# A change to a kernel

A Trainium2 kernel in raw Bass. Each change is traced through the code before it is run; then its result is given, and at the end why.

## The inputs

From the reference program:

~~~python
D_MODEL = 1024
BATCH = 1
SEQ = 256
DEPTH = 1
MEM_LEN = 256
MOBA_HEADS = 8
MOBA_HEAD_DIM = 64
MOBA_BLOCK = 256
MOBA_TOPK = 3
MOBA_Q_CHUNK = 32
RET_HEADS = 4
RET_QK_DIM = 128
RET_V_DIM = 128
RET_CHUNK = 128
ROPE_BASE = 10000.0
MEM_HEADS = 4
MEM_HEAD_DIM = 128
REL_BUCKETS = 32
REL_MAX_DIST = 2048
D_FF = 2816
CONV_WIDTH = 3
EPS = 1e-6
NEG_INF = -1e30
MOBA_W = MOBA_HEADS * MOBA_HEAD_DIM
RET_QK_W = RET_HEADS * RET_QK_DIM
RET_V_W = RET_HEADS * RET_V_DIM
MEM_W = MEM_HEADS * MEM_HEAD_DIM
IN_SIZES = (MOBA_W, MOBA_W, MOBA_W, RET_QK_W, RET_QK_W, RET_V_W, RET_V_W, MEM_W, D_MODEL, D_MODEL, D_MODEL)
IN_SPLIT_AT = tuple(int(s) for s in np.cumsum(IN_SIZES)[:-1])
D_IN = int(sum(IN_SIZES))
DEPTH_2 = 2
CHUNK = 64
RMS_EPS = 1e-6
M_HEADS = 4
M_HEAD_DIM = D_MODEL // 4
M_WIDTH = M_HEADS * M_HEAD_DIM
CONV_K = 4
P_GROUPS = 4
P_WINDOWS = (2, 4, 8, 16)
P_GROUP_DIM = D_MODEL // 4
P_WIDTH = P_GROUPS * P_GROUP_DIM
A_OUT_IN = M_WIDTH + P_WIDTH
C_HEADS = 8
def setup_inputs(seed=0):
    out = dict(first_inputs(seed))
    for name, value in second_inputs(seed + 1).items():
        if name != "x":
            out[name + "_2"] = value
    return out
def setup_inputs(seed=0):
    import zlib
    import numpy as np
    out = dict(_drawn_inputs(seed))
    spreads = {}
    factors = {'g_mix': 2.688,
     'ret_gn_gain': 5.795,
     'g_mem': 8.0,
     'g_ffn': 2.864,
     'conv_b': 2.73,
     'a_conv_b_2': 4.038,
     'a_head_norm_g_2': 7.662,
     'a_skip_2': 8.0,
     'c_norm_g_2': 8.0,
     'c_q_norm_g_2': 8.0,
     'c_kv_norm_g_2': 8.0,
     'c_qn_g_2': 8.0,
     'c_kn_g_2': 8.0}
    for name, (base, spread) in spreads.items():
        noise = np.random.default_rng([zlib.crc32(name.encode()), seed]).standard_normal(out[name].shape)
        drawn = base * np.exp(spread * noise) if base else spread * noise
        out[name] = jnp.asarray(drawn.astype(out[name].dtype))
    for name, factor in factors.items():
        out[name] = (out[name] * factor).astype(out[name].dtype)
    return out
~~~

## The kernel

This version passes the check below. Parts that the changes do not touch are left out, as marked.

~~~python
from contextlib import ExitStack
import numpy as np
import concourse.bass as bass
from concourse import mybir
F32 = mybir.dt.float32
F32R = mybir.dt.float32r
I32 = mybir.dt.int32
ALU = mybir.AluOpType
ACT = mybir.ActivationFunctionType
AX = mybir.AxisListType.X
P = 128
D = 1024
S = 256
T = S // P
# ... lines 15 to 22 left out
MOBA_H, RET_H, MEM_H, ML_H, MLA_H = 8, 4, 4, 4, 8
TRI = 384
# ... lines 25 to 36 left out
    at, first, chunks = 0, {}, []
# ... lines 38 to 74 left out
                  ("qn_pe", 64), ("kn_pe", 64), ("b_i", 1), ("b_f", 1)]:
    PCOL[_name] = (_n, _w)
    _n += _w
NPAR = _n
MOBA0, RET0, MEM0 = 10, 18, 22
ML0 = p0("aout")
CQ_STEP = p0("ukv") + 1
SCALED = {"mem": 0, "mix": 1, "ckv": p0("cu") + 3, "cq": p0("ukv")}
RS = {"mem": 1, "mix": 2, "ml": 3, "mla": 4, "ckv": 5, "cq": 6}
HALF = {"mix": 0, "ml": 1, "mla": 2}
KT = {"wout": 0, "down": 1, "aout": 4}
RES = {"wout": 0, "down": 4, "aout": 8}
HS = {"ffn": 0, "final": 1, "ml": 2, "mla": 3}
TURNED_FROM = {"ffn": "wout", "ml": "down", "mla": "aout"}
SUMS = ["mem", "mix", "ffn", "final", "ml", "mla", "ckv", "cq"]
CU = {"ckv": (0, 256), "pe": (256, 320), "cq": (320, 704)}
CUW = (320, 384)
Z0 = p0("cz")
def piece_of(e):
    return Z0 + (e + 2) // 2
def head_at(n):
    for kind, start, count in (("moba", MOBA0, MOBA_H), ("ret", RET0, RET_H), ("mem", MEM0, MEM_H)):
# ... lines 97 to 104 stand in the diff
    return JOBS.index((kind, h))
SMAX = [j for j in range(len(JOBS)) if JOBS[j][0] != "ret"]
TURNED = [j for j in range(len(JOBS)) if JOBS[j][0] != "moba" or JOBS[j][1] % 2 == 0]
def program(nc, ins, out):
    ctx = ExitStack()
    with ctx:
        def sb(name, shape, dt=F32):
            return ctx.enter_context(nc.sbuf_tensor(name, shape, dt))
        def sem(name):
            return ctx.enter_context(nc.semaphore(name))
        def overlay(size, *groups):
            made = []
            for group in groups:
                with ExitStack() as own:
                    made.append([own.enter_context(nc.sbuf_tensor(*g)) for g in group])
            sb(f"overlay_{groups[0][0][0]}", [P, size // 4], F32)
            return made
        raw = sb("raw", [P, RING, PIECE])
        whi = sb("whi", [P, RING, PIECE], F32R)
        wlo = sb("wlo", [P, RING, PIECE], F32R)
        [[x0hi, x0lo], [_x0, xt], [u_up], [v_ml]] = overlay(
            16384, [("x0hi", [P, KB, S], F32R), ("x0lo", [P, KB, S], F32R)],
# ... lines 127 to 137 left out
            57344,
            [("tok", [P, 14, T, 512], F32)],
            [("hthi", [P, FB, S], F32R), ("htlo", [P, FB, S], F32R),
             ("gbuf", [P, 2, 2, S], F32), ("ubuf", [P, 2, 2, S], F32), ("gfin", [P, D], F32)],
            [("ybhi", [P, KB, S], F32R), ("yblo", [P, KB, S], F32R), ("om", [P, T, D], F32),
             ("xmhi", [P, KB, S], F32R), ("xmlo", [P, KB, S], F32R), ("zm", [P, KB, S], F32),
             ("xc", [P, KB, S], F32)],
            [("f1", [P, PIECE], F32), ("f2", [P, PIECE], F32), ("f3", [P, PIECE], F32),
             ("q_ml", [P, KB, S], F32), ("k_ml", [P, KB, S], F32)],
            [("f4", [P, PIECE], F32), ("f5", [P, PIECE], F32), ("f6", [P, PIECE], F32),
             ("xp", [P, T, D], F32), ("zp", [P, KB, S], F32)],
            [("cz", [P, T, D], F32), ("qn_c", [P, T, MLA_H, P], F32), ("qp_c", [P, T, MLA_H, 64], F32),
             ("kn_c", [P, T, MLA_H, P], F32), ("v_c", [P, T, MLA_H, P], F32), ("kpe", [P, T, MLA_H, 64], F32),
             ("cu", [P, T, 704], F32), ("cqhi", [P, 5, S], F32R), ("cqlo", [P, 5, S], F32R)],
            [("f7", [P, PIECE], F32), ("f8", [P, PIECE], F32), ("f9", [P, PIECE // 2], F32),
             ("f10", [P, PIECE], F32), ("f11", [P, PIECE], F32), ("f12", [P, PIECE // 2], F32),
             ("ohi", [P, MLA_H, S], F32R), ("olo", [P, MLA_H, S], F32R)])
        xres = sb("xres", [P, T, D])
        [[xn], [qk_t, prob]] = overlay(
            8192, [("xn", [P, T, D], F32)],
            [("qk_t", [P, 2, 512], F32), ("prob", [P, 2, 512], F32)])
        prob_t = sb("prob_t", [P, 2, 512])
# ... lines 160 to 166 stand in the diff
             ("csin", [P, T, 32], F32), ("ccos", [P, T, 32], F32), ("ang", [P, 2, T, 32], F32),
             ("kpr", [P, T, 64], F32)])
        ident = sb("ident", [P, P])
# ... lines 170 to 176 stand in the diff
        hs = sb("hs", [P, 4, T, 2])
        rrow = sb("rrow", [P, S])
        rs_a = sb("rs_a", [P, 2, 16])
        junk = sb("junk", [P, S])
        nmax = sb("nmax", [P, 4, T])
        psumr = sb("psumr", [P, 4, T])
        rsum = sb("rsum", [P, T])
        bn = sb("bn", [P, T, 6])
        mv = sb("mv", [P, T, 2])
        wgate = sb("wgate", [P, KB, 8])
        wghi = sb("wghi", [P, KB, 8], F32R)
        wglo = sb("wglo", [P, KB, 8], F32R)
        gcol = sb("gcol", [P, 2, T, 4])
        posi = sb("posi", [P, T], I32)
        posf = sb("posf", [P, T])
        kss = sb("kss", [P, 2, T, MLA_H])
# ... lines 193 to 199 stand in the diff
        A = [ctx.enter_context(nc.psum_tensor(f"head{i}", [P, 512], F32)) for i in range(4)]
        s_piece = [sem(f"piece_loaded{i}") for i in range(RING)]
        s_hi = sem("hi_ready")
        s_lo = sem("lo_ready")
        s_mm = sem("piece_multiplied")
        s_part = sem("chunk_in_piece_multiplied")
        s_emptied = {"act": sem("chunk_emptied_by_act"), "dve": sem("chunk_emptied_by_dve"),
                     "res": sem("residual_added")}
        s_res = s_emptied["res"]
        s_kt, s_hg, s_diag, s_rm, s_rrow, s_tap, s_tapx, s_zd = (sem(n) for n in (
            "first_tokens_multiplied", "final_gain_applied", "diagonal_ready", "row_multiplied", "row_tile_ready",
            "conv_taps_done", "xm_taps_done", "gated_by_tanh"))
        s_act = sem("act_own_order")
        s_dve = sem("dve_own_order")
        s_pool = sem("pool_own_order")
        s_x, s_par, s_mem, s_c1, s_c2, s_gfin, s_pos, s_rel = (sem(n) for n in (
            "x_loaded", "params_loaded", "mem_loaded", "consts1_loaded", "consts2_loaded",
            "gfin_loaded", "positions_loaded", "rel_loaded"))
        s_memt, s_xt, s_inhi, s_inlo, s_hi0, s_lo0 = (sem(n) for n in (
            "mem_columns_loaded", "x_columns_loaded", "inputs_hi", "inputs_lo", "first_half_hi", "first_half_lo"))
# ... lines 220 to 228 stand in the diff
        s_rot, s_ident, s_half = sem("rotated"), sem("ident_loaded"), sem("halves_ready")
        s_tanh, s_cv, s_gelu, s_h, s_hhi, s_hlo = (sem(n) for n in (
            "tanh_ready", "conv_last_tap", "gelu_ready", "ffn_hidden", "ffn_hidden_hi", "ffn_hidden_lo"))
        s_conv, s_fhi = sem("conv_ready"), sem("form_hi_ready")
        s_gh, s_gl, s_gm, s_gg, s_gt, s_gr, s_gx, s_gct, s_gcol = (sem(n) for n in (
            "gate_weights_hi", "gate_weights_lo", "gates_multiplied", "gates_scaled", "gates_shifted",
            "gate_rows", "gate_rows_act", "gate_cols_turned", "gate_cols"))
        s_xmlo, s_silu, s_xclo, s_mixm, s_mixhi, s_mixlo, s_yb, s_ybhi, s_yblo = (sem(n) for n in (
            "xm_lo", "xc_tanh", "xc_lo", "pool_mixed", "mix_hi", "mix_lo", "yb_ready", "yb_hi", "yb_lo"))
        s_mo, s_mw, s_mx, s_mp, s_mden, s_mss, s_mn, s_mt, s_mya, s_myhi, s_mylo = (sem(n) for n in (
            "ml_scored", "ml_w", "ml_exp", "ml_probs", "ml_denominator", "ml_squares", "ml_normed", "ml_turned",
            "ya_ready", "ya_hi", "ya_lo"))
        s_sin, s_ang = sem("sines_ready"), sem("angles_ready")
        s_csq, s_csqr, s_cpe, s_crk, s_ckpe, s_ckn = (sem(n) for n in (
            "mla_squared", "mla_squares_read", "mla_pe_ready", "mla_k_rstd", "mla_k_pe_ready", "mla_k_scaled"))
        s_rs = sem("rstd_ready")
        s_ot, s_ohi, s_olo, s_cz, s_co, s_out = (sem(n) for n in (
            "mla_o_turned", "mla_o_hi", "mla_o_lo", "mla_z_multiplied", "mla_out_multiplied", "out_ready"))
        s_lpt = sem("mla_pe_turned")
        s_lt, s_ltq, s_ltp, s_ls, s_lse, s_lx, s_lp, s_lpe, s_lo_, s_ln = (sem(n) for n in (
            "mla_turned", "mla_qk_copied", "mla_pe_copied", "mla_scored", "mla_biased", "mla_probs",
            "mla_probs_turned", "mla_probs_copied", "mla_weighed", "mla_done"))
        s_gat = sem("gate_weights_loaded")
        s_rc = sem("rotary_loaded")
        s_zero = sem("zeros_ready")
        s_hm = sem("ml_h_gated")
# ... lines 255 to 260 stand in the diff
            return par[:, a:a + 1]
        hc = lambda i: half[:, i:i + 1]
        def wait_chunk(eng, c):
            _, _, piece, part = CHUNKS[c]
            if part is None:
                eng.wait_ge(s_mm, piece + 1)
            else:
                eng.wait_ge(s_part, part)
        def chunk_free(eng, c):
            if c >= 0:
                eng.wait_ge(s_emptied[CHUNKS[c][0]], CHUNKS[c][1])
        def bank(c, t=0):
            return G[2 * (c % 2) + t]
        def fills(name):
            base, kb = TURN[name]
            return base, (kb + 1) // 2, kb
        DEST = {"ya": (x1hi, x1lo, 0),
                "yr": (x1hi, x1lo, 4), "ym": (x0hi, x0lo, 4), "merged": (x0hi, x0lo, 0),
                "ffn": (x1hi, x1lo, 0), "ml": (x0hi, x0lo, 0), "mla": (x0hi, x0lo, 0),
                "ckv": (cqhi, cqlo, 0), "cq": (cqhi, cqlo, 2)}
        GAIN = {"ffn": "g_ffn", "ml": "a_norm", "mla": "c_norm",
                "ckv": "ckv_norm", "cq": "cq_norm"}
        def gain(name, kb):
# ... lines 284 to 349 left out
        def _(pe):
            mm = nc.tensor.matmul
            def passes(o, xh, xl, wh, wl, start, stop):
                mm(o, xh, wh, start=start, stop=False)
                mm(o, xh, wl, start=False, stop=False)
                return mm(o, xl, wh, start=False, stop=stop)
            def passes_t(o, xh, xl, wh, wl, start, stop):
                mm(o, wh, xh, start=start, stop=False)
                mm(o, wh, xl, start=False, stop=False)
                return mm(o, wl, xh, start=False, stop=stop)
# ... lines 360 to 379 left out
            def turn(name, which, ts=(0, 1)):
                base, n, kbs = fills(name)
                for i in which:
# ... lines 383 to 387 left out
                    if name == "ya":
                        pe.wait_ge(s_jn, job("moba", MOBA_H - 1) + 1)
# ... lines 390 to 413 left out
            def row_tile(n):
                pe.wait_ge(s_diag, n)
                for t in range(T):
                    i = mm(A[0][:, t * P:t * P + P], ones[:, :], junk[:, t * P:t * P + P], start=True, stop=True)
# ... lines 418 to 483 left out
                        for b in range(2):
                            i = half_block(p, n, b, kb)
                    i.then_inc(s_mm, 1)
            def half_block(p, n, b, kb):
                r = (p + n) % RING
                ws = slice(b * P + kb * 2 * P, b * P + kb * 2 * P + P)
                return passes_t(bank(c0("up") + n)[:, b * S:b * S + S], x1hi[:, kb, :], x1lo[:, kb, :],
                                whi[:, r, ws], wlo[:, r, ws], kb == 0 and b == 0, kb == KB - 1 and b == 1)
            def head_turn(p):
                if head_at(p) is None:
                    return
                kind, h = head_at(p)
                j = job(kind, h)
                if j not in TURNED:
                    return
                n = TURNED.index(j)
                if kind == "moba" and h == 0:
                    chunk_free(pe, c0("qkv") + 2)
                if kind == "ret" and h == 0:
                    pe.wait_ge(s_rot, 1)
                if kind == "mem" and h == 0:
                    chunk_free(pe, c0("qkv") + 7)
# ... lines 506 to 512 stand in the diff
                for i, s_ in enumerate((qs, ks)):
                    for t in range(T):
                        ins_ = nc.tensor.transpose(A[0][:, i * S + t * P:i * S + t * P + P],
                                                   tok[:, s_, t, c], ident[:, :])
                ins_.then_inc(s_jt, 1)
            def turned_buf(j):
                n = max(i for i, m in enumerate(TURNED) if m <= j)
                return n, qk_t[:, n % 2, :]
            def head_score(p):
                if head_at(p - 1) is None:
                    return
                kind, h = head_at(p - 1)
                j = job(kind, h)
                n, qk = turned_buf(j)
                pe.wait_ge(s_jte, n + 1)
                if j >= 1:
                    pe.wait_ge(s_jse, j)
                if kind == "moba":
                    rows_ = slice((h % 2) * 64, (h % 2) * 64 + 64)
                    mm(A[1][:, 0:P], qk[rows_, 0:P], qk[rows_, S:S + P], start=True, stop=True)
                    i = mm(A[1][:, P:P + S], qk[rows_, P:S], qk[rows_, S:2 * S], start=True, stop=True)
                elif kind == "ret":
                    mm(A[1][:, 0:S], qk[:, S:S + P], qk[:, 0:S], start=True, stop=True)
                    i = mm(A[1][:, S:S + P], qk[:, S + P:2 * S], qk[:, P:S], start=True, stop=True)
                else:
                    for t in range(T):
                        i = mm(A[1][:, t * S:t * S + S], qk[:, t * P:t * P + P], qk[:, S:2 * S],
# ... lines 540 to 554 left out
                    ins_ = nc.tensor.transpose(A[2][:, i * P:i * P + P], prob[:, j % 2, col:col + P],
                                               ident[:, :])
                ins_.then_inc(s_jp, 1)
            def head_weigh(p):
                if head_at(p - 3) is None:
                    return
                kind, h = head_at(p - 3)
                j = job(kind, h)
                if j >= 1:
                    pe.wait_ge(s_jn, j)
                if kind == "ret":
                    pe.wait_ge(s_jse, j + 1)
                    chunk_free(pe, c0("qkv") + 5)
                    src = [(0, 0, 0), (1, 0, P), (1, 1, 2 * P)]
                    buf, vs, w = prob[:, j % 2, :], 5, P
                else:
                    pe.wait_ge(s_jpe, SMAX.index(j) + 1)
                    src = [(t, k, i * P) for i, (t, k, _) in enumerate(prob_blocks(kind))]
                    buf = prob_t[:, SMAX.index(j) % 2, :]
                    vs, w = (2, 64) if kind == "moba" else (9, P)
                for i, (t, k, col) in enumerate(src):
                    last = mm(A[3][:, t * P:t * P + w], buf[:, col:col + P],
# ... lines 577 to 590 stand in the diff
                    i = passes_t(A[1][0:8, 0:S], x0hi[:, kb, :], x0lo[:, kb, :],
                                 wghi[:, kb, :], wglo[:, kb, :], kb == 0, kb == KB - 1)
                i.then_inc(s_gm, 1)
            def gate_shift():
                pe.wait_ge(s_gg, 1)
                mm(A[1][0:4, S:2 * S], ident[0:8, 4:8], rows[0:8, 0, :], start=True, stop=True).then_inc(s_gt, 1)
            def gate_cols():
                pe.wait_ge(s_gx, 3)
                pe.wait_ge(s_gr, 2)
                for g, row in enumerate((1, 3)):
                    for t in range(T):
                        i = nc.tensor.transpose(A[1][:, (g * T + t) * 4:(g * T + t) * 4 + 4],
                                                rows[0:4, row, t * P:t * P + P], ident[0:4, 0:4])
                i.then_inc(s_gct, 1)
            def pool_mix(p):
                b = p - (p0("pool") - 3)
                if not 0 <= b < 4:
                    return
                if b == 0:
                    pe.wait_ge(s_c2, 80)
                    chunk_free(pe, c0("xp") + 1)
                if b >= 2:
                    pe.wait_ge(s_mixlo, b - 1)
                for j in range(2):
                    cb = 2 * b + j
                    for st in range(T):
                        i = mm(A[2 + b % 2][:, j * S:j * S + S], xp[:, st, cb * P:cb * P + P],
                               poolb[:, cb // 2, st, :], start=st == 0, stop=st == T - 1)
                i.then_inc(s_mixm, 1)
            def ml_weigh(h):
                pe.wait_ge(s_mp, h + 1)
                for t in range(T):
                    for i, st in enumerate(range(t + 1)):
                        col = t * P if st == 0 else S
                        mm(A[3][:, t * S:t * S + S], prob[:, h % 2, col:col + P],
                           v_ml[:, st, h * S:h * S + S], start=i == 0, stop=st == t)
                for t in range(T):
                    for i, st in enumerate(range(t + 1)):
                        col = t * P if st == 0 else S
                        last = mm(A[0][:, 400 + t:401 + t], prob[:, h % 2, col:col + P], ones[:, 0:1],
                                  start=i == 0, stop=st == t)
                return last
            def ml_score(h):
                chunk_free(pe, c0("wk") + h)
                for st in range(T):
                    o = A[1][:, 0:S] if st == 0 else A[1][:, S:S + P]
                    qs = slice(0, S) if st == 0 else slice(P, S)
                    for d in range(2):
                        i = mm(o, k_ml[:, 2 * h + d, st * P:st * P + P], q_ml[:, 2 * h + d, qs],
                               start=d == 0, stop=d == 1)
                return mm(A[0][:, 0:S], sel[0:4, h, :], rows[0:4, 2, :], start=True, stop=True)
# ... lines 642 to 695 left out
            def mla_score(h):
# ... lines 697 to 702 left out
                for t, (o, kw) in enumerate((((0), P), ((P), S))):
                    mm(A[1][:, o:o + kw], qk[:, t * P:t * P + P], qk[:, S:S + kw], start=True, stop=False)
                    i = mm(A[1][:, o:o + kw], pt[rows_, t * P:t * P + P], pt[rows_, S:S + kw],
# ... lines 706 to 717 left out
            def mla_weigh(h):
# ... lines 719 to 721 left out
                for i, (t, k) in enumerate(((0, 0), (1, 0), (1, 1))):
                    last = mm(A[3][:, t * P:t * P + P], prob_t[:, h % 2, i * P:i * P + P],
# ... lines 724 to 776 left out
                    if 2 <= e < MLA_H + 2:
                        mla_prob_turn(e - 2)
                    if 1 <= e < MLA_H + 1:
                        mla_score(e - 1)
                    if e < MLA_H:
                        mla_turn(e)
                    if e < 2:
                        mla_pe_turn(2 * e)
                        mla_pe_turn(2 * e + 1)
                    if e < 6:
                        z_unit(e)
                    else:
                        out_unit(e)
            def first_piece():
                for half in range(2):
                    pe.wait_ge(*((s_lo0, 1) if half == 0 else (s_lo, 1)))
                    for t in range(T):
                        ts = slice(t * P, t * P + P)
                        for kb in (2 * half, 2 * half + 1):
                            pe.wait_ge(s_inlo, kb // 2 + 1)
                            ws = slice(kb * 512, kb * 512 + 512)
                            i = passes(bank(0, t)[:, :], x1hi[:, kb, ts], x1lo[:, kb, ts], whi[:, 0, ws],
                                       wlo[:, 0, ws], kb == 0, False)
# ... lines 800 to 807 stand in the diff
                head_turn(p)
                ml_step(p)
                for name, which in turn_steps(p):
                    turn(name, which)
                if p == p0("xp") + 3:
                    row_tile(2)
                    gate_logits()
                if p == p0("xp") + 5:
                    gate_shift()
                if p == p0("xp") + 9:
                    gate_cols()
                pool_mix(p)
                for name, of in (("wout", "merged"), ("xp", "ml"), ("cu", "mla")):
                    if p == p0(name):
                        pe.wait_ge(s_tlo, fills(of)[0] + 2)
                    if p == p0(name) + 1:
                        turn(of, (2, 3))
                    if p == p0(name) + 2:
                        pe.wait_ge(s_tlo, fills(of)[0] + 4)
                for name, of in (("ukv", "ckv"), ("uq", "cq")):
                    if p == p0(name):
                        pe.wait_ge(s_tlo, sum(fills(of)[:2]))
                if p in (p0("up") + 1, p0("down") + 10, p0("aout") + 7):
# ... lines 831 to 839 left out
                if name in CROSSED:
                    mid = {p0("wout") + 3: lambda: turn("ffn", (0, 1)),
                           p0("cu") + 3: lambda: turn("ckv", (0,))}.get(p)
# ... lines 843 to 935 left out
        def _(act):
            count = [0]
            def order(i):
                count[0] += 1
                i.then_inc(s_act, 1)
                act.wait_ge(s_act, count[0])
            def split(p):
# ... lines 943 to 947 left out
                nc.scalar.copy(whi[:, p % RING, :], raw[:, p % RING, :]).then_inc(s_hi, 1)
# ... lines 949 to 979 left out
            def row_copy(n):
                act.wait_ge(s_rm, n)
                nc.scalar.copy(rrow[:, :], A[0][:, 0:S]).then_inc(s_rrow, 1)
# ... lines 983 to 1039 left out
                        act.wait_ge(s_xt, 16)
                    for kb in (2 * i, 2 * i + 1):
                        last = nc.scalar.activation(hi[:, kb, :], src[:, kb, :], ACT.Copy, scale=pcol(col, kb))
                    last.then_inc(s_inhi, 1)
            def split_first():
                act.wait_ge(s_piece[0], 16)
                nc.scalar.copy(whi[:, 0, 0:D], raw[:, 0, 0:D]).then_inc(s_hi0, 1)
                nc.scalar.copy(whi[:, 0, D:PIECE], raw[:, 0, D:PIECE]).then_inc(s_hi, 1)
            def turn_hi(name, which):
                base, _, kbs = fills(name)
                hi, _, d0 = DEST[name]
                act.wait_ge(s_mm, FREE[name])
                for i in which:
                    if i == 2 and name in FREE_2:
                        act.wait_ge(s_mm, FREE_2[name])
                    act.wait_ge(s_turn, base + i + 1)
                    b, m = turn_bank(name, i), min(2, kbs - 2 * i)
                    if isinstance(gain(name, 0), float):
                        last = nc.scalar.activation(
                            hi[:, d0 + 2 * i:d0 + 2 * i + 2, :].rearrange("p k s -> p (k s)"), b[:, :],
                            ACT.Copy, scale=gain(name, 0))
                    else:
                        for j in range(m):
# ... lines 1063 to 1073 stand in the diff
                    n = SMAX.index(j)
                    w = len((0, 1, 2, 3) if JOBS[j][0] == "mem" else (0, 1, 2)) * P
                    act.wait_ge(s_jp, n + 1)
                    nc.scalar.copy(prob_t[:, n % 2, 0:w], A[2][:, 0:w]).then_inc(s_jpe, 1)
                if head_at(p - 1) and head_at(p - 1)[0] != "ret":
                    kind, h = head_at(p - 1)
                    j = job(kind, h)
                    n = SMAX.index(j)
                    act.wait_ge(s_jse, j + 1)
                    spans = ((0, S), (S, 2 * S)) if kind == "mem" else ((0, P), (P, TRI))
                    for t, (a, b) in enumerate(spans):
                        i = nc.scalar.activation(prob[:, j % 2, a:b], prob[:, j % 2, a:b], ACT.Exp,
                                                 bias=nmax[:, n % 4, t:t + 1], scale=1.0,
                                                 accum_out=psumr[:, n % 4, t:t + 1])
                    i.then_inc(s_jx, 1)
            def ml_act(p):
                e = p - ML0
                if 0 <= e < ML_H:
                    act.wait_ge(s_mw, e + 1)
                    w = prob_t[:, e % 2, :]
                    nc.scalar.activation(w[:, 0:S], w[:, 0:S], ACT.Exp, bias=gcol[:, 0, 0, e:e + 1], scale=1.0)
                    nc.scalar.activation(w[:, S:TRI], w[:, S:TRI], ACT.Exp,
                                         bias=gcol[:, 0, 1, e:e + 1], scale=1.0).then_inc(s_mx, 1)
# ... lines 1097 to 1106 left out
                for h in {3: (0,), 4: (1,), 5: (2, 3)}.get(e, ()):
# ... lines 1108 to 1127 left out
            def gates_act(p):
# ... lines 1129 to 1137 left out
                if q == 9:
                    act.wait_ge(s_gct, 1)
                    nc.scalar.copy(gcol[:, :, :, :].rearrange("p a t h -> p (a t h)"),
# ... lines 1141 to 1179 left out
            def mla_tail():
# ... lines 1181 to 1184 left out
                for e in range(14):
# ... lines 1186 to 1189 left out
                    if 2 <= e < MLA_H + 2:
                        act.wait_ge(s_lp, e - 1)
                        nc.scalar.copy(prob_t[:, e % 2, 0:TRI], A[2][:, 0:TRI]).then_inc(s_lpe, 1)
                    if e in (2, 6):
                        z_tanh((e - 2) // 4)
                    if 1 <= e < MLA_H + 1:
                        h = e - 1
                        act.wait_ge(s_lse, h + 1)
                        for t, (a, b) in enumerate(((0, P), (P, TRI))):
# ... lines 1199 to 1202 left out
                    if e < 2:
                        for k in (2 * e, 2 * e + 1):
                            act.wait_ge(s_lpt, k + 1)
                            nc.scalar.copy(pe_q[:, k, :], A[3 - k % 2][:, :]).then_inc(s_ltp, 1)
                    k_scale(e + 2)
            def empty(p, late):
                for c, (owner, number, end, part) in enumerate(CHUNKS):
# ... lines 1210 to 1221 left out
                    if name in ("memkv", "qkv", "z"):
# ... lines 1223 to 1235 left out
                        if name == "z" and n == 4:
                            act.wait_ge(s_jo, MOBA_H)
# ... lines 1238 to 1254 left out
                    elif name == "xm":
# ... lines 1256 to 1259 left out
                        nc.scalar.copy(xmhi[:, 2 * n:2 * n + 2, :].rearrange("p k s -> p (k s)"),
# ... lines 1261 to 1280 left out
                    elif name == "wv":
                        for t in range(T):
                            done = nc.scalar.copy(v_ml[:, t, n * 512:n * 512 + 512], bank(c, t)[:, :])
# ... lines 1284 to 1303 left out
                    elif name == "ukv":
                        if n == 0:
                            act.wait_ge(s_rs, RS["ckv"])
                        dst = (kn_c, kn_c, v_c, v_c)[n][:, :, 4 * (n % 2):4 * (n % 2) + 4, :]
                        for t in range(T):
                            done = nc.scalar.activation(dst[:, t].rearrange("p h d -> p (h d)"), bank(c, t)[:, :],
                                                        ACT.Copy, scale=rs_col("ckv", t))
                    if owner == "act":
                        done.then_inc(s_emptied["act"], 1)
            act.wait_ge(s_par, 16)
            input_hi("mem", (0, 1))
            act.dma_start(relb[0:32, :], ins["rel_bias"]).then_inc(s_rel, 16)
            act.dma_start(onehot[:, :], ins["onehot"]).then_inc(s_c1, 16)
            split_first()
            act.dma_start(xres[:, :, :].rearrange("p t d -> p (t d)"), ins["x"]).then_inc(s_x, 16)
            act.dma_start(decay[:, :, :].rearrange("p h n -> p (h n)"), ins["decay"]).then_inc(s_c1, 16)
            act.dma_start(rcos[:, :, :].rearrange("p t n -> p (t n)"), ins["rcos"]).then_inc(s_rc, 16)
            act.dma_start(rsin[:, :, :].rearrange("p t n -> p (t n)"), ins["rsin"]).then_inc(s_rc, 16)
            act.dma_start(wgate[:, :, :].rearrange("p k g -> p (k g)"), ins["wgate"]).then_inc(s_gat, 16)
            act.dma_start(posi[:, :], ins["positions"]).then_inc(s_pos, 16)
            input_hi("mem", (2, 3))
            split(1)
            for p in range(Z0):
# ... lines 1327 to 1334 stand in the diff
                if p == 2:
                    input_hi("mix", range(4))
                if p == 20:
                    act.wait_ge(s_gat, 16)
                    nc.scalar.copy(wghi[:, :, :], wgate[:, :, :]).then_inc(s_gh, 1)
                if p == p0("aout") + 4:
                    mla_angles()
                boundary(p)
                for name, step in SCALED.items():
                    if step == p:
                        squares(name)
                for name, which in turn_steps(p):
                    turn_hi(name, which)
                if p == p0("up"):
                    act.dma_start(gfin[:, :], ins["gfin"]).then_inc(s_gfin, 16)
                    for dst, src in ((poolb[:, :, :, :].rearrange("p g t s -> p (g t s)"), "poolb"),
                                     (mtri[:, :], "mtri"), (mmla[:, :], "mmla"), (invf[:, :], "invf"),
                                     (sel[:, :, :].rearrange("p h n -> p (h n)"), "sel")):
                        act.dma_start(dst, ins[src]).then_inc(s_c2, 16)
                gates_act(p)
                i = p - p0("up")
                if 3 < i < 25 and i % 2 == 0:
                    act.wait_ge(s_h, (i - 2) // 2)
                    k = i - 4
                    nc.scalar.copy(hthi[:, k:k + 2, :], ubuf[:, (k // 2) % 2, :, :]).then_inc(s_hhi, 1)
# ... lines 1360 to 1363 left out
                if p0("pool") - 3 <= p <= p0("pool"):
                    b = p - (p0("pool") - 3)
                    act.wait_ge(s_mixm, b + 1)
                    nc.scalar.copy(x1hi[:, 2 * b:2 * b + 2, :].rearrange("p k s -> p (k s)"),
                                   A[2 + b % 2][:, :]).then_inc(s_mixhi, 1)
                if p == p0("pool") + 1:
                    for g in range(4):
                        chunk_free(act, c0("pool") + g)
                        nc.scalar.copy(ybhi[:, 2 * g:2 * g + 2, :].rearrange("p k s -> p (k s)"),
# ... lines 1373 to 1380 left out
        def _(dve):
            V = nc.vector
            count = [0]
            def order(i):
                count[0] += 1
                i.then_inc(s_dve, 1)
                dve.wait_ge(s_dve, count[0])
# ... lines 1388 to 1575 left out
            def head_dve(p):
# ... lines 1577 to 1605 left out
                if head_at(p - 1):
# ... lines 1607 to 1610 left out
                    if kind == "ret":
                        V.tensor_tensor(pr[:, 0:TRI], A[1][:, 0:TRI], decay[:, h, :], ALU.mult).then_inc(s_jse, 1)
                    else:
                        n = SMAX.index(j)
                        if kind == "moba":
                            if h == 0:
                                dve.wait_ge(s_bias, 16 * MOBA_H)
                            V.scalar_tensor_tensor(pr[:, 0:P], A[1][:, 0:P], 0.125, bias[:, h, P:S],
                                                   ALU.mult, ALU.add)
                            order(V.scalar_tensor_tensor(pr[:, P:TRI], A[1][:, P:TRI], 0.125, bias[:, h, :],
                                                         ALU.mult, ALU.add))
                            spans = ((0, P), (P, TRI))
# ... lines 1623 to 1656 left out
            def ml_dve(p):
# ... lines 1658 to 1662 left out
                if 0 <= e < ML_H:
                    w = prob_t[:, e % 2, :]
                    V.tensor_tensor(w[:, 0:S], A[0][:, 0:S], mtri[:, :], ALU.add)
                    V.tensor_tensor(w[:, S:TRI], A[0][:, P:S], mtri[:, 0:P], ALU.add).then_inc(s_mw, 1)
# ... lines 1667 to 1671 left out
                if 0 <= e < ML_H:
                    dve.wait_ge(s_mx, e + 1)
                    V.tensor_tensor(prob[:, e % 2, 0:TRI], A[1][:, 0:TRI], prob_t[:, e % 2, 0:TRI],
# ... lines 1675 to 1739 left out
            def mla_pe_k():
# ... lines 1741 to 1747 left out
                order(V.tensor_tensor(kpr[:, :, :], cu[:, :, a_:b_],
                                      par[:, kp:kp + 64].unsqueeze(1).broadcast_to([P, T, 64]), ALU.mult))
# ... lines 1750 to 1757 left out
            def mla_k():
# ... lines 1759 to 1768 left out
                for t in range(T):
                    r = rqk[:, 1, t, :].unsqueeze(2)
                    i = V.tensor_tensor(kpe[:, t, :, :], kpr[:, t, :].unsqueeze(1).broadcast_to([P, MLA_H, 64]),
                                        r.broadcast_to([P, MLA_H, 64]), ALU.mult)
# ... lines 1773 to 1795 left out
            def mla_bias(h):
                pr = prob[:, h % 2, :]
                dve.wait_ge(s_ls, h + 1)
                for t, (a, b) in enumerate(((0, P), (P, TRI))):
# ... lines 1800 to 1802 left out
                for t, (a, b) in enumerate(((0, P), (P, TRI))):
# ... lines 1804 to 1852 left out
            def empty(p):
                for c, (owner, number, end, part) in enumerate(CHUNKS):
# ... lines 1855 to 1875 left out
                    elif name in ("up", "xm", "zp", "zm"):
# ... lines 1877 to 1884 left out
                        i = V.tensor_tensor(dst, bank(c)[:, :].rearrange("p (b s) -> p b s", b=2),
                                            rrow[:, :].unsqueeze(1).broadcast_to([P, 2, S]), ALU.mult)
# ... lines 1887 to 1925 left out
                    if step == p:
                        normed(name)
                for name, which in turn_steps(p):
                    turn_lo(name, which)
                if p0("pool") - 3 <= p <= p0("pool"):
                    b = p - (p0("pool") - 3)
                    dve.wait_ge(s_mixhi, b + 1)
                    V.tensor_tensor(x1lo[:, 2 * b:2 * b + 2, :].rearrange("p k s -> p (k s)"),
                                    A[2 + b % 2][:, :],
                                    x1hi[:, 2 * b:2 * b + 2, :].rearrange("p k s -> p (k s)").bitcast(F32),
                                    ALU.subtract).then_inc(s_mixlo, 1)
                if p == p0("ukv"):
                    mla_pe_k()
                if p == p0("uq") + 2:
                    mla_q_pe()
                empty(p)
            mla_tail()
        @block.gpsimd
        def _(pool):
            Q = nc.gpsimd
            count = [0]
            def order(i):
# ... lines 1948 to 1970 stand in the diff
            pool.wait_ge(s_rc, 32)
            for s_, c in ((3, 3), (4, 4)):
                chunk_free(pool, c0("qkv") + c)
                for t in range(T):
                    v = tok[:, s_, t, :].rearrange("p (h d) -> p h d", h=RET_H)
                    a, b = v[:, :, 0:64], v[:, :, 64:128]
                    cos = rcos[:, t, :].unsqueeze(1).broadcast_to([P, RET_H, 64])
                    sin = rsin[:, t, :].unsqueeze(1).broadcast_to([P, RET_H, 64])
                    tmp = tok[:, 12, :, :].rearrange("p t (n h d) -> p (t n) h d", n=2, h=RET_H)
                    Q.tensor_tensor(tmp[:, 0], a, cos, ALU.mult)
                    Q.tensor_tensor(tmp[:, 1], b, sin, ALU.mult)
                    Q.tensor_tensor(tmp[:, 2], a, sin, ALU.mult)
                    order(Q.tensor_tensor(tmp[:, 3], b, cos, ALU.mult))
                    Q.tensor_tensor(a, tmp[:, 0], tmp[:, 1], ALU.subtract)
                    order(Q.tensor_tensor(b, tmp[:, 2], tmp[:, 3], ALU.add))
            Q.memset(junk[:, :], 0.0).then_inc(s_rot, 1)
            for i in range(11):
                u = ubuf[:, i % 2, :, :]
                pool.wait_ge(s_gelu, i + 1)
                pool.wait_ge(s_tap, 2 * i + 2)
                Q.tensor_tensor(u, gbuf[:, i % 2, :, :], u, ALU.mult).then_inc(s_h, 1)
                pool.wait_ge(s_hhi, i + 1)
                Q.tensor_tensor(htlo[:, 2 * i:2 * i + 2, :], u, hthi[:, 2 * i:2 * i + 2, :].bitcast(F32),
                                ALU.subtract).then_inc(s_hlo, 1)
            Q.memset(rows[0:4, 4, :], 0.0).then_inc(s_zero, 1)
            for g in range(4):
                pool.wait_ge(s_ybhi, g + 1)
                k = slice(2 * g, 2 * g + 2)
                Q.tensor_tensor(yblo[:, k, :].rearrange("p k s -> p (k s)"), ybt[:, g, :],
# ... lines 2000 to 2002 left out
            for blk in range(KB):
                i = Q.tensor_scalar(xc[:, blk, :], xc[:, blk, :], hc(12 + blk), None, ALU.mult)
# ... lines 2005 to 2008 left out
            for t in range(T):
                v = qpe[:, t, :, :]
                order(Q.tensor_tensor(v, qp_c[:, t, :, :],
                                      par[:, qp:qp + 64].unsqueeze(1).broadcast_to([P, MLA_H, 64]), ALU.mult))
                a, b = v[:, :, 0:32], v[:, :, 32:64]
                cos = ccos[:, t, :].unsqueeze(1).broadcast_to([P, MLA_H, 32])
                sin = csin[:, t, :].unsqueeze(1).broadcast_to([P, MLA_H, 32])
                tmp = pe_t[:, :, :].rearrange("p a (n h d) -> p (a n) h d", n=2, h=MLA_H)
                Q.tensor_tensor(tmp[:, 0], a, cos, ALU.mult)
                Q.tensor_tensor(tmp[:, 1], b, sin, ALU.mult)
                Q.tensor_tensor(tmp[:, 2], a, sin, ALU.mult)
                order(Q.tensor_tensor(tmp[:, 3], b, cos, ALU.mult))
                Q.tensor_tensor(a, tmp[:, 0], tmp[:, 1], ALU.subtract)
                i = Q.tensor_tensor(b, tmp[:, 2], tmp[:, 3], ALU.add)
# ... lines 2023 to 2028 left out
def constants():
    f = lambda a: np.ascontiguousarray(a, dtype=np.float32)
    i = np.arange(P)
    onehot = np.zeros((P, TRI), np.float32)
    d = 255 - np.arange(TRI)
    for j in range(TRI):
        if d[j] >= 0:
            onehot[rel_buckets(d[j:j + 1])[0], j] = 1.0
        else:
            onehot[32, j] = NEG
# ... lines 2039 to 2059 left out
    return {"ident": f(np.eye(P)), "onehot": onehot, "decay": f(dec.reshape(P, -1)),
            "rcos": f(to_tiles(np.cos(ang))), "rsin": f(to_tiles(np.sin(ang))),
# ... lines 2062 to 2140 left out
def kernel(**inputs):
# ... lines 2142 to 2147 left out
    ins = {n: nc.dram_tensor(f"in_{n}", v.shape, mybir.dt.from_np(v.dtype), kind="ExternalInput").ap()
           for n, v in arrays.items()}
    out = nc.dram_tensor("out_x", (S, D), F32, kind="ExternalOutput").ap()
# ... lines 2151 to 2153 left out
~~~

## The check

Each version is built for the chip and then run in the instruction-level simulator with its race detector on. The run must end, and the outputs must be finite and agree with the reference within bounds. A version can fail by a data race, a semaphore race, a deadlock, NaN or inf, wrong values, a read of memory that it has not written, or a refusal by the build. The simulator fills memory that was never written with NaN and refuses most reads of bytes that still belong to an earlier tile.

## Change 1, to the kernel above

~~~diff
--- before.py
+++ after.py
@@ -97,8 +97,7 @@
         if start <= n < start + count:
             return kind, n - start
     return None
-def rel_heads(n):
-    return {9: (6, 7)}.get(n, (n - 3,) if 3 <= n < 9 else ())
+REL_STEP = 3
 LATE_SPLIT = (p0("up"), p0("xp") - 1, p0("xp"), p0("xp") + 1, p0("cu") - 1, p0("cu"), p0("cu") + 1)
 JOBS = [head_at(n) for n in range(MOBA0, MEM0 + MEM_H)]
 def job(kind, h):
@@ -160,7 +159,7 @@
         [[bias, decay, rcos, rsin, onehot, brows], [poolb, mtri, mmla, invf, sel, rows, csin, ccos, ang, kpr]] = overlay(
             8192 + RET_H * TRI * 4 + 1024 + 3 * TRI * 4,
             [("bias", [P, MOBA_H, S], F32), ("decay", [P, RET_H, TRI], F32), ("rcos", [P, T, 64], F32),
-             ("rsin", [P, T, 64], F32), ("onehot", [P, TRI], F32), ("brows", [P, 2, TRI], F32)],
+             ("rsin", [P, T, 64], F32), ("onehot", [P, TRI], F32), ("brows", [P, TRI], F32)],
             [("poolb", [P, 4, T, S], F32), ("mtri", [P, S], F32), ("mmla", [P, TRI], F32),
              ("invf", [P, 32], F32), ("sel", [P, ML_H, P], F32),
              ("rows", [8, 5, S], F32),
@@ -170,7 +169,7 @@
         par = sb("par", [P, NPAR])
         half = sb("half", [P, 20])
         relb = sb("relb", [P, MOBA_H])
-        relw = sb("relw", [P, 2, P])
+        ones = sb("ones", [P, P])
         stats = sb("stats", [P, 32])
         rstd = sb("rstd", [P, 32])
         hrstd = sb("hrstd", [P, 3, T])
@@ -193,7 +192,6 @@
         qss = sb("qss", [P, T, MLA_H])
         kpss = sb("kpss", [P, T])
         rqk = sb("rqk", [P, 2, T, MLA_H])
-        ones = relw[:, 0, :]
         hm = [qk_t[:, i, :].rearrange("p (t d) -> p t d", t=T) for i in range(2)]
         ybt = om[:, :, :].rearrange("p t (n s) -> p (t n) s", s=512)
         G = [ctx.enter_context(nc.psum_tensor(f"gemm{i}", [P, 512], F32)) for i in range(4)]
@@ -220,9 +218,8 @@
         s_memt = [s_memt, sem("mem_columns_loaded_2")]
         s_ss, s_turn, s_thi, s_tlo = (sem(n) for n in (
             "squares_summed", "turned", "turned_hi", "turned_lo"))
-        s_rb, s_rbw, s_rbs, s_bias = (sem(n) for n in (
-            "rel_rows", "rel_lhs", "rel_rows_copied", "bias_loaded"))
-        s_rbd = [sem(f"rel_rows_stored{i}") for i in range(2)]
+        s_rb, s_rbs, s_rbd, s_bias = (sem(n) for n in (
+            "rel_rows", "rel_rows_copied", "rel_rows_stored", "bias_loaded"))
         s_jt, s_jte, s_js, s_jse, s_jx, s_jp, s_jpe, s_jo, s_jn = (sem(n) for n in (
             "head_turned", "head_turned_copied", "head_scored", "scores_biased", "probs_ready",
             "probs_turned", "probs_turned_copied", "head_weighed", "head_done"))
@@ -255,6 +252,7 @@
         s_mskip = sem("ml_skip_scaled")
         s_memset = sem("memset")
         s_store = sem("out_stored")
+        rows_out = nc.dram_tensor("bias_row", (MOBA_H, TRI), F32, kind="Internal").ap()
         scratch = nc.dram_tensor("bias_rows", (MOBA_H, P * TRI), F32, kind="Internal").ap()
         def pcol(name, i=0):
             a = PCOL[name][0] + i
@@ -506,7 +504,7 @@
                 if n >= 1:
                     pe.wait_ge(s_jte, n)
                 else:
-                    pe.wait_ge(s_rbs, MOBA_H)
+                    pe.wait_ge(s_rbs, 1)
                     pe.wait_ge(s_ident, 16)
                 qs, ks = {"moba": (0, 1), "ret": (3, 4), "mem": (7, 8)}[kind]
                 c = slice((h // 2 if kind == "moba" else h) * P, (h // 2 if kind == "moba" else h) * P + P)
@@ -577,14 +575,11 @@
                               tok[:, vs, k, h * w:h * w + w],
                               start=k == 0, stop=i + 1 == len(src) or src[i + 1][0] != t)
                 last.then_inc(s_jo, 1)
-            def rel_rows(h):
-                pe.wait_ge(s_rbw, h + 1)
-                if h >= 1:
-                    pe.wait_ge(s_rbs, h)
-                else:
-                    pe.wait_ge(s_c1, 32)
-                mm(A[3][:, 0:TRI], relw[0:33, h % 2, :], onehot[0:33, :],
-                   start=True, stop=True).then_inc(s_rb, 1)
+            def rel_rows():
+                pe.wait_ge(s_memset, 1)
+                pe.wait_ge(s_rel, 16)
+                pe.wait_ge(s_c1, 32)
+                mm(A[3][0:MOBA_H, 0:TRI], relb[0:33, :], onehot[0:33, :], start=True, stop=True).then_inc(s_rb, 1)
             def gate_logits():
                 pe.wait_ge(s_gl, 1)
                 for kb in range(KB):
@@ -800,8 +795,8 @@
                 i.then_inc(s_mm, 1)
             first_piece()
             for p in range(1, Z0):
-                for h in rel_heads(p):
-                    rel_rows(h)
+                if p == REL_STEP:
+                    rel_rows()
                 head_weigh(p)
                 head_prob_turn(p)
                 head_score(p)
@@ -1063,11 +1058,9 @@
                             last = nc.scalar.activation(hi[:, d0 + 2 * i + j, :], b[:, j * S:j * S + S],
                                                         ACT.Copy, scale=gain(name, 2 * i + j))
                     last.then_inc(s_thi, 1)
-            def rel_copy(h):
-                act.wait_ge(s_rb, h + 1)
-                if h >= 2:
-                    act.wait_ge(s_rbd[h % 2], 16 * (h // 2))
-                nc.scalar.copy(brows[:, h % 2, :], A[3][:, 0:TRI]).then_inc(s_rbs, 1)
+            def rel_copy():
+                act.wait_ge(s_rb, 1)
+                nc.scalar.copy(brows[0:MOBA_H, :], A[3][0:MOBA_H, 0:TRI]).then_inc(s_rbs, 1)
             def head_act(p):
                 if head_at(p - 2) and head_at(p - 2)[0] != "ret":
                     j = job(*head_at(p - 2))
@@ -1327,8 +1320,8 @@
                 if p not in LATE_SPLIT:
                     split(p + 2)
                 empty(p - 1, True)
-                for h in rel_heads(p):
-                    rel_copy(h)
+                if p == REL_STEP:
+                    rel_copy()
                 head_act(p)
                 ml_act(p)
                 xc_act(p)
@@ -1948,23 +1941,14 @@
                 count[0] += 1
                 i.then_inc(s_pool, 1)
                 pool.wait_ge(s_pool, count[0])
-            Q.memset(relw[32:33, :, :], 1.0).then_inc(s_memset, 1)
-            pool.wait_ge(s_memset, 1)
-            pool.wait_ge(s_rel, 16)
-            for h in range(MOBA_H):
-                if h >= 2:
-                    pool.wait_ge(s_rb, h - 1)
-                Q.tensor_copy(relw[0:32, h % 2, :], relb[0:32, h:h + 1].broadcast_to([32, P])).then_inc(s_rbw, 1)
-                if h >= 1:
-                    pool.wait_ge(s_rbs, h)
-                    pool.dma_start(scratch[h - 1].rearrange("(p n) -> p n", p=P), brows[:, (h - 1) % 2, :])\
-                        .then_inc(s_rbd[(h - 1) % 2], 16)
-            pool.wait_ge(s_rbs, MOBA_H)
-            Q.memset(ones, 1.0).then_inc(s_memset, 1)
-            pool.dma_start(scratch[MOBA_H - 1].rearrange("(p n) -> p n", p=P), brows[:, (MOBA_H - 1) % 2, :])\
-                .then_inc(s_rbd[(MOBA_H - 1) % 2], 16)
-            for i in range(2):
-                pool.wait_ge(s_rbd[i], 16 * MOBA_H // 2)
+            Q.memset(ones[:, :], 1.0)
+            Q.memset(relb[32:33, :], 1.0).then_inc(s_memset, 1)
+            pool.wait_ge(s_rbs, 1)
+            pool.dma_start(rows_out, brows[0:MOBA_H, :]).then_inc(s_rbd, 16)
+            pool.wait_ge(s_rbd, 16)
+            pool.dma_start(scratch.rearrange("h (p n) -> h p n", p=P),
+                           rows_out.unsqueeze(1).broadcast_to([MOBA_H, P, TRI])).then_inc(s_rbd, 16)
+            pool.wait_ge(s_rbd, 32)
             for h in range(MOBA_H):
                 pool.dma_start(bias[:, h, :], scratch[h, P - 1:P - 1 + P * (TRI - 1)]
                                .rearrange("(p n) -> p n", p=P)[:, 0:S]).then_inc(s_bias, 16)
~~~

### Trace

1. The diff, hunk by hunk.
- `rel_heads` gives way to `REL_STEP = 3`.
- `brows` shrinks from `[P, 2, TRI]` to `[P, TRI]`; the overlay size stays.
- `relw` is removed; `ones` becomes its own `[P, P]` tensor; the alias `ones = relw[:, 0, :]` goes.
- `s_rbw` goes; `s_rbd` becomes a single semaphore.
- New DRAM tensor `rows_out`, shape `(8, 384)`.
- `head_turn`, n = 0: waits `s_rbs >= 1` instead of 8.
- `rel_rows()`: one matmul into `A[3][0:8, 0:384]` from `relb[0:33, :]` and `onehot[0:33, :]`, with waits on `s_memset`, `s_rel`, `s_c1`; called at p = 3.
- `rel_copy()`: one ScalarE copy into `brows[0:8, :]`; called at p = 3.
- GpSimd: two memsets, a DMA `brows` to `rows_out`, a broadcast DMA `rows_out` to `scratch`, waits on `s_rbd` at 16 and 32.

2. Space. `relw` was 2 × 128 × 4 = 1024 bytes a partition, `ones` is 512. The first overlay group drops from 8192 + 6144 + 1024 + 1536 + 3072 = 19968 bytes to 18432, inside the unchanged 19968. The placeholder keeps its size, so only tensors after `ones` move, down by 512 bytes. SBUF use falls.

3. Does the matmul read only written bytes? `relb[0:32, :]` is written by `act.dma_start(relb[0:32, :], ins["rel_bias"]).then_inc(s_rel, 16)`, met by `pe.wait_ge(s_rel, 16)`. Row 32 is written by `Q.memset(relb[32:33, :], 1.0).then_inc(s_memset, 1)`, met by `pe.wait_ge(s_memset, 1)`. DMA and memset touch partitions 0 to 31 and 32, disjoint bytes. `onehot` and `decay` each add 16 to `s_c1`; the wait is for 32, the total of both. All 33 rows of both operands have a writer and a wait.

4. Is `s_memset >= 1` still unambiguous? The old block incremented it twice (row 32 of `relw`, then `ones`), the new block once. A left-out wait for 2 would hang, and a further left-out increment could meet the wait for 1. The printed lines hold no such wait or increment; uses of `s_memset` in left-out lines cannot be seen. As printed: one increment, one wait for 1.

5. Is the matmul legal? Stationary operand `relb[0:33, :]` is K = 33, M = 8; moving is 33 × 384; output is 8 partitions × 384 fp32 = 1536 bytes, inside one 2 KiB bank, starting at partition 0, as do both inputs. `start=True` clears the written-bits of bank `A[3]` on quadrant 0 only; no group is open there at p = 3, since `head_weigh` first acts at p − 3 = 10, and each of its groups begins with `start=k == 0`. The memset at start partition 32 with one partition begins on a quadrant boundary.

6. Values. Output row h, column j is the sum over k of `relb[k, h] * onehot[k, j]`: the bucket bias of head h where `d[j] >= 0`, and 1.0 × NEG through row 32 elsewhere. The old form put this row on all 128 partitions and stored it as `scratch[h]` viewed `(p n)`. The new form gives `scratch[h, p*384 + n] = rows_out[h, n]` for every p: the same contents. The skewed read is unchanged: element (p, n) lies at 127 + 383p + n, that is row position 127 − p + n. For p = 0, n = 0: 127. For p = 127, n = 255: 127 + 48641 + 255 = 49023, below 128 × 384 = 49152. Every byte read was written by the broadcast.

7. The chain to `bias`. PE increments `s_rb` on the matmul itself; `act.wait_ge(s_rb, 1)`; the copy reads partitions 0 to 7 of `A[3]`, exactly those written, and increments `s_rbs`; `pool.wait_ge(s_rbs, 1)` precedes the first DMA. Can two DMAs fill one count of `s_rbd`? The Trainium skill, "DMA: Bandwidth & Descriptors", warns of that for two DMAs in flight on one semaphore, and requires a wait between a DMA and a later one reading its bytes. Here `pool.wait_ge(s_rbd, 16)` stands before the second is issued, so 16 comes from the first alone, and `pool.wait_ge(s_rbd, 32)` stands before the eight loads of `bias`. Those sum to 128 = `16 * MOBA_H`, the DVE wait.

8. Is the broadcast DMA legal? The same page permits a repeating source and forbids a repeating destination. The step-0 dimension is on the source, in the middle; the destination names each element once; the last dimension is a contiguous 1536 bytes. That makes 8 × 128 = 1024 runs, each way, on the GpSimd queue. The Trainium skill, "Debugging Trainium Hangs", names overflow of the descriptor carveout for that queue without a count; at 16 bytes a descriptor, 1024 take 16 KiB in all against rings of 16 partitions × 16 KiB, which is room enough if they are spread over those partitions. It likely fits.

9. Reuse of `A[3]`. The copy must finish before `head_weigh` writes the bank at p = 13. At p = 10, `head_turn` with n = 0 runs `pe.wait_ge(s_rbs, 1)`, and `s_rbs` reaches 1 only by that copy. PE passes this wait three steps before the write.

10. Who orders the reads of `ones`? It is now written by `Q.memset(ones[:, :], 1.0)`, first on GpSimd, with no increment of its own. Readers are `row_tile` and `ml_weigh` on PE. The next memset's increment on `s_memset` comes from a different instruction, so is there more? At p = 18, `head_turn` has `pe.wait_ge(s_rot, 1)`, fed by `Q.memset(junk[:, :], 0.0).then_inc(s_rot, 1)`, which follows several `order(...)` calls. Those instructions cover all 128 partitions, and each Q7 core is strict FIFO over its own 16 partitions by the Trainium skill, "TensorE: Matmul & The Clock Gate". Each core's share of the `ones` memset therefore precedes its share of those instructions. `row_tile(2)` sits at `p0("xp") + 3` and `ml_weigh` after `ML0`; the call of `row_tile(1)` is left out, though it reads `junk`, which lies behind `s_rot` as well.

11. Removed waits. `s_rbw`, `pool.wait_ge(s_rb, h - 1)` and the two-slot `s_rbd` waits guarded reuse of `relw` and `brows` slots; each buffer is now written once. GpSimd's waits on `s_memset` and `s_rel` guarded its read of `relb`, now on PE. The second overlay group is loaded at `p0("up")`, long after `s_bias` reaches 128, which lies behind the read of `brows`.

12. Deadlock? PE at p = 3 needs the GpSimd memsets, which have no wait before them, and three DMAs that ACT issues before its loop, as in the old `rel_rows(0)` at p = 3. ACT at p = 3 needs `s_rb >= 1`; GpSimd needs only ACT's copy. No cycle forms.

13. Weighing. No fault follows from the printed lines. Open points are a left-out use of `s_memset`, the un-signalled memset of `ones`, and the builder's handling of the broadcast. The riskiest new access is the DRAM-to-DRAM read of `rows_out`, closed by `pool.wait_ge(s_rbd, 16)`. The version should pass.

Verdict before the run: it passes the check (chance of passing: 77 in 100).

### Result

The version failed with a data race.

~~~text
RaceCondition: Serialization hazard (Pool instruction with Q7 core 2 writing SBUF partitions 32-47 then Pool instruction with Q7 core 0 writing SBUF partitions 32-47): the earlier instruction is Pool instruction #5 and engine Pool is only synchronized with Pool instructions through #4 when the current instruction issues; two Q7 cores both reading, or both writing, the same 16 SBUF partitions at the same time can corrupt data and hang the Pool engine (seen on trn2 hardware). Make the Pool engine wait for the earlier instruction's completion before it issues the current one.
Earlier instruction:
I-7937 :  PL Memset out=[dt.float32@ones_set:[[128, 128], [1, 128]]] mode=Const constant=1065353216 
Current instruction:
I-7938 :  PL Memset out=[dt.float32@relb_set+256:[[8, 1], [1, 8]]] mode=Const constant=1065353216  update:S[memset]++1
~~~

## Trying a fix

The message names two adjacent memsets. The earlier, Pool instruction #5, is `Q.memset(ones[:, :], 1.0)`: 128 partitions from start 0, so core 2 writes 32-47. The current one is `Q.memset(relb[32:33, :], 1.0)`: cores are counted from the operand's start partition, so core 0 serves partition 32, in the same group 32-47. Pool is synchronized only through #4, because the change put no wait between them; the old code waited on `s_memset` after its row memset. Step 10's argument from each core's own 16 partitions fails for a start of 32. A repair can make Pool wait for #5; swapping the lines alone would leave the same overlap. `order` does it without changing the count of `s_memset`. The next printed Pool arithmetic follows `pool.wait_ge(s_rbs, 1)`, which already covers the `relb` memset through PE and ACT.

~~~diff
--- before.py
+++ after.py
@@ -1942,5 +1942,5 @@
                 i.then_inc(s_pool, 1)
                 pool.wait_ge(s_pool, count[0])
-            Q.memset(ones[:, :], 1.0)
+            order(Q.memset(ones[:, :], 1.0))
             Q.memset(relb[32:33, :], 1.0).then_inc(s_memset, 1)
             pool.wait_ge(s_rbs, 1)
~~~

`order` increments `s_pool` on the `ones` memset and waits for that count before the `relb` memset issues, so cores 2 and 0 no longer overlap on 32-47. PE's wait on `s_memset` then covers `ones` too. The helper raises its own later counts along with `s_pool`; only a left-out wait on a fixed `s_pool` value would be disturbed. The wait depends on nothing outside Pool. The broadcast DMA, not yet seen to run, is the main remaining risk, so passing is likely. Chance of passing: 88 in 100.

The patched version passed the check.

The run confirms that the wait between the two memsets ends the race, and that the broadcast DMA and the single matmul pass this check; the patched version was not run on a chip. The patch cures the fault: the second memset issues only after the first has completed. It gives up only the overlap of these two memsets and no part of the change. The printed lines show no other place to mend.

## Why change 1 failed

The deciding rule is in the message: two Q7 cores must not both read, or both write, the same 16 partitions at once, whatever tensors these belong to. Consecutive Pool instructions are no barrier between the cores: the message counts Pool as synchronized only through #4.

Before the change, `pool.wait_ge(s_memset, 1)` directly followed the row memset, and the `ones` memset came only after `pool.wait_ge(s_rbs, MOBA_H)`. By the message, such an overlap can corrupt data and hang Pool on trn2; this version was not run on a chip.

The trace in hindsight. Step 10 went wrong. It saw that the `ones` memset had "no increment of its own", but asked only about its readers on PE, resting on "each Q7 core is strict FIFO over its own 16 partitions". That assumed a core always serves the same partitions. For the printed later instructions that it names, which start at partition 0, the assumption does hold; for the `relb` memset, which starts at partition 32, it does not. No step compared the memset with its next neighbour on Pool.

Step 11 said that GpSimd's waits on `s_memset` and `s_rel` "guarded its read of `relb`". That holds for `s_rel` alone: in the old code `s_memset` followed the memset of `relw[32:33, :, :]`, and `pool.wait_ge(s_memset, 1)` held every later Pool instruction until that memset had completed. Nor did `s_rbw` guard reuse, as that step has it: it told PE that a slot of `relw` was filled. The removal of this wait of Pool on Pool, behind a memset starting at partition 32, was the printed sign. Step 5 checked the start partition of the new `relb[32:33, :]` memset for legality only. Step 13's "No fault follows from the printed lines" is false: both memsets, and the lack of a wait between them, are printed. The counts in steps 2, 6 and 7 hold.

To carry over. When two GpSimd compute instructions both read, or both write, a common group of 16 partitions, and their operands start at different partitions so that different cores serve it, check that the later one waits, directly or through another engine, for the earlier one's completion. This holds even if the tensors differ and even if other instructions stand between the two. A removed `pool.wait_ge` on Pool's own increment should be checked as a possible guard of this kind.
